# A change to a kernel

A Trainium2 kernel in Tile. Each change is traced through the code before it is run; then its result is given, and at the end why.

## The inputs

From the reference program:

~~~python
D_MODEL = 1024
BATCH = 1
SEQ = 256
DEPTH = 2
RMS_EPS = 1e-6
D_FF = 2816
SSD_WIDTH = D_MODEL
SSD_HEADDIM = 64
SSD_HEADS = SSD_WIDTH // SSD_HEADDIM
SSD_GROUPS = 2
SSD_HPG = SSD_HEADS // SSD_GROUPS
SSD_STATE = 128
SSD_CONV = 5
SSD_CHUNK = 128
SSD_XBC = SSD_WIDTH + 2 * SSD_GROUPS * SSD_STATE
MLA_HEADS = 8
MLA_Q_LORA = D_MODEL // 4
MLA_KV_LORA = D_MODEL // 8
MLA_NOPE = 64
MLA_ROPE = 32
MLA_QK = MLA_NOPE + MLA_ROPE
MLA_V = 64
MLA_WIDTH = MLA_HEADS * MLA_V
ROPE_BASE = 10000.0
ATTN_BLOCK = 128
CONV_WIDTH = D_MODEL // 2
CONV_GROUPS = 8
CONV_K = 3
D_MIX = SSD_WIDTH + MLA_WIDTH + CONV_WIDTH
IN_SIZES = (SSD_WIDTH, SSD_XBC, 2 * SSD_HEADS, MLA_Q_LORA, MLA_KV_LORA, MLA_ROPE, CONV_WIDTH, CONV_WIDTH, CONV_WIDTH)
D_IN = SSD_WIDTH + SSD_XBC + 2 * SSD_HEADS + MLA_Q_LORA + MLA_KV_LORA + MLA_ROPE + 3 * CONV_WIDTH
kernel_name = 'hybrid_ssd_mla_conv_macaron_encoder'
~~~

The reference program's inputs, by name, type and shape:

~~~text
x: float32 [1, 256, 1024]
positions: int32 [1, 256]
ffn1_norm: float32 [2, 1024]
ffn1_w_gate: float32 [2, 1024, 2816]
ffn1_w_up: float32 [2, 1024, 2816]
ffn1_w_down: float32 [2, 2816, 1024]
mix_norm: float32 [2, 1024]
w_in: float32 [2, 1024, 4544]
ssd_conv_w: float32 [2, 5, 1536]
ssd_conv_b: float32 [2, 1536]
ssd_dt_bias: float32 [2, 2, 16]
ssd_a_log: float32 [2, 2, 16]
ssd_d: float32 [2, 16]
ssd_norm: float32 [2, 1024]
mla_q_norm: float32 [2, 256]
mla_w_uq: float32 [2, 256, 768]
mla_kv_norm: float32 [2, 128]
mla_w_ukv: float32 [2, 128, 1024]
mla_q_head_norm: float32 [2, 96]
mla_k_head_norm: float32 [2, 96]
mla_out_norm: float32 [2, 512]
conv_w: float32 [2, 3, 512]
conv_out_norm: float32 [2, 512]
w_out: float32 [2, 2048, 1024]
ffn2_norm: float32 [2, 1024]
ffn2_w_gate: float32 [2, 1024, 2816]
ffn2_w_up: float32 [2, 1024, 2816]
ffn2_w_down: float32 [2, 2816, 1024]
~~~

## The kernel

This version passes the check below. Parts that the changes do not touch are left out, as marked.

~~~python
import math
from contextlib import ExitStack
import concourse.bass as bass
import concourse.tile as tile
from concourse import mybir
from concourse._compat import with_exitstack
from concourse.masks import make_identity
F32 = mybir.dt.float32
F32R = mybir.dt.float32r
I32 = mybir.dt.int32
AF = mybir.ActivationFunctionType
ALU = mybir.AluOpType
AX = mybir.AxisListType
PSUM = bass.MemoryType.PSUM
P = 128
D = 1024
S = 256
NT = S // P
KT = D // P
DEPTH = 2
FF = 2816
EPS = 1e-6
H = 16
HD = 64
NH = 8
QK = 96
HALF = 16
OFF_Z, OFF_XBC, OFF_DT = 0, 1024, 2560
OFF_CH, OFF_CB, OFF_CC = 3008, 3520, 4032
TQ = 448
MAGIC = 12582912.0
BF16 = mybir.dt.bfloat16
AHEAD_DMA, AHEAD_SPLIT = 2, 2
WB, NT2, NT1 = 6, 15, 13
ORDER = [('x', 4), ('c', 0), ('u', 0), ('x', 5), ('x', 1), ('c', 1), ('x', 3), ('x', 0), ('x', 2), ('c', 2), ('c', 3), ('c', 4), ('z', 3), ('c', 5), ('z', 1), ('z', 2)]
SIDE = {'latents': 4, 'cb': 9, 'decays': 6, 'f3': 17, 'qT': 12, 'kT': 13, 'xs0': 18, 'xs1': 22, 'mla': 14, 'mla_b': 1, 'mla_c': 2, 'st': 26, 'mla_out': 23, 'mla_end': 29, 'conv_out': 28, 'conv_end': 30, 'ssd': 18, 'ssd_b': 4, 'end0': 31, 'turn0': 36, 'end1': 40, 'turn1': 42}
POOL_FFN, POOL_MIX = [0, 1, 2, 3, 4, 6], [2, 3, 11, 12, 14, 16, 17, 20, 21, 22, 23, 25, 26, 27, 32, 34, 36, 38, 39, 40, 41, 42, 45, 49]
FREE_FFN, FREE_MIX = [], [4, 5]
GROUP = 2
PRE, GET_N, GET_KT = 4, 1, 7
WARM, X_AT, TURN_AT, RS_GATE, POOL_FIRST, SCALE_ACT = 6, 0, (1, 0), 2, [], [0, 2]
POOL_SUMS = [9, 10, 12]
KC = -0.703952253
KA, KB, KK = 10.0 / (3.0 * KC ** 2), 5.0 / KC ** 4, 0.375 * KC ** 5
@with_exitstack
def trunk(ctx: ExitStack, tc: tile.TileContext, I: dict, out: bass.AP):
    nc = tc.nc
    V, A, T, G = nc.vector, nc.scalar, nc.tensor, nc.gpsimd
    const = ctx.enter_context(tc.tile_pool(name="const", bufs=1))
    par = ctx.enter_context(tc.tile_pool(name="par", bufs=1))
    res = ctx.enter_context(tc.tile_pool(name="res", bufs=1))
    rawp = ctx.enter_context(tc.tile_pool(name="raw", bufs=3))
    whi = ctx.enter_context(tc.tile_pool(name="whi", bufs=WB))
    wlo = ctx.enter_context(tc.tile_pool(name="wlo", bufs=WB))
    t2k = ctx.enter_context(tc.tile_pool(name="t2k", bufs=NT2))
    t1k = ctx.enter_context(tc.tile_pool(name="t1k", bufs=NT1))
    ykp = ctx.enter_context(tc.tile_pool(name="yk", bufs=4))
    b4p = ctx.enter_context(tc.tile_pool(name="b4", bufs=6))
    mixp = ctx.enter_context(tc.tile_pool(name="mix", bufs=1))
    sm = ctx.enter_context(tc.tile_pool(name="sm", bufs=8))
    psp = ctx.enter_context(tc.tile_pool(name="ps", bufs=8, space=PSUM))
    uid = [0]
    def nm(s):
        uid[0] += 1
        return f"{s}{uid[0]}"
    def bank():
        return psp.tile([P, 512], F32, tag="ps", name=nm("ps"))
    def t2():
        return t2k.tile([P, 512], F32, tag="t2", name=nm("t2"))
    def t2r():
        return t2k.tile([P, 512], F32R, tag="t2", name=nm("t2r"))
    def t1():
        return t1k.tile([P, S], F32, tag="t1", name=nm("t1"))
    def small(n, dt=F32):
        if n <= 8:
            return sm.tile([P, 8], dt, tag="s8", name=nm("sm"), bufs=48)[:, :n]
        return sm.tile([P, 64], dt, tag="s64", name=nm("sm"))[:, :n]
    idle = const.tile([P, P], BF16, name="idle")
    V.memset(idle, 0.0)
    pw = bank()
    for _ in range(WARM):
        T.matmul(pw, idle, idle.unsqueeze(1).to_broadcast([P, 4, P]), start=True, stop=True)
    x = res.tile([P, NT, D], F32, name="x")
    def load_x(t):
        for c in range(2):
            cs = slice(c * 512, (c + 1) * 512)
            nc.sync.dma_start(out=x[:, t, cs], in_=I["x"][0, t * P:(t + 1) * P, cs])
    load_x(0)
    ident = const.tile([P, P], F32, name="ident")
    make_identity(nc, ident)
    def tri(name, op, mult):
        t = const.tile([P, P], F32, name=name)
        G.memset(t, 1.0)
        G.affine_select(out=t, in_=t, compare_op=op, fill=0.0, base=0,
                        pattern=[[-mult, P]], channel_multiplier=mult)
        return t
    SL = tri("SL", ALU.is_gt, 1)
    LI = tri("LI", ALU.is_ge, 1)
    SU = tri("SU", ALU.is_gt, -1)
    UI = tri("UI", ALU.is_ge, -1)
    identb = const.tile([P, P], BF16, name="identb")
    A.activation(out=identb, in_=ident, func=AF.Copy)
    neg = const.tile([P, 2, P], BF16, name="neg")
    sel = const.tile([P, 32], BF16, name="sel")
    inv = const.tile([P, HALF], F32, name="inv")
    def derived_constants():
        for d, m in enumerate((UI, LI)):
            behind(V.tensor_scalar(out=neg[:, d, :], in0=m, scalar1=-1.0, scalar2=1e30, op0=ALU.add, op1=ALU.mult), st["recent"])
        s2 = small(32)
        behind(V.tensor_tensor(out=s2, in0=ident[:, 0:32], in1=ident[:, 32:64], op=ALU.add), st["recent"])
        behind(V.tensor_tensor(out=sel, in0=s2, in1=ident[:, 64:96], op=ALU.add), st["recent"])
        for i in range(HALF):
            G.memset(inv[:, i:i + 1], float(10000.0 ** (-i / HALF)))
    def columns(l, name, dma, srcs, width=P):
        rows = t2()[:, :width]
        n = 0
        at = {}
        for key, src in srcs:
            m = src.shape[0]
            behind(dma.dma_start(out=rows[n:n + m, :], in_=src), st["split_pool"])
            at[key] = n
            n += m
        def turn():
            ps = bank()
            T.transpose(ps[:width, :n], rows[:n, :], ident[:n, :n])
            pt = par.tile([width, n], F32, name=f"{name}{l}")
            V.tensor_copy(pt, ps[:width, :n])
            for key, n0 in at.items():
                params[l][key] = lambda i=0, n0=n0: pt[:, n0 + i:n0 + i + 1]
            return pt, at
        return turn
    def chunks(a):
        return a.rearrange("(c p) -> c p", p=P)
    def load_params(l, dma):
# ... lines 135 to 142 left out
        br = par.tile([P, 144], F32, name=f"br{l}")
        o = 0
        for key, src in (("gq", I["mla_q_head_norm"][l, 64:QK]), ("gk", I["mla_k_head_norm"][l, 64:QK]),
                         ("dtb", I["ssd_dt_bias"][l].rearrange("a b -> (a b)")),
                         ("al", I["ssd_a_log"][l].rearrange("a b -> (a b)")), ("d", I["ssd_d"][l])):
            m = src.shape[0]
            behind(dma.dma_start(out=br[:, o:o + m], in_=src.partition_broadcast(P)), st["split_pool"])
            prm[key] = br[:, o:o + m]
            o += m
        def turn():
            pt, at = turn_pt()
            for n0, n1, c in ((at["cw"], at["cw"] + 72, 0.5), (at["mn"], at["mn"] + 8, KK), (at["mx"], at["mx"] + 16, KK)):
                behind(V.tensor_scalar(out=pt[:, n0:n1], in0=pt[:, n0:n1], scalar1=c, scalar2=None, op0=ALU.mult),
                       st["recent"])
            hd, _ = turn_hd()
            behind(V.tensor_scalar(out=hd[:64, 0:1], in0=hd[:64, 0:1], scalar1=float(QK) ** -0.5, scalar2=None,
                                   op0=ALU.mult), st["recent"])
            G.memset(hd[64:QK, :], 1.0)
            behind(V.tensor_scalar(out=prm["gq"], in0=prm["gq"], scalar1=float(QK) ** -0.5, scalar2=None, op0=ALU.mult),
                   st["recent"])
        return turn
    specs = []
    def cols(w, l, c0, n):
        return w[l, :, c0:c0 + n].rearrange("(k p) f -> p k f", p=P)
    def add(ap, shape, units):
        specs.append((ap, shape, units))
    two = [(slice(None), slice(0, P)), (slice(None), slice(P, 256))]
    kk = [(slice(0, 4), slice(None)), (slice(4, 8), slice(None))]
    rr = [(slice(0, 1), slice(None)), (slice(1, 2), slice(None))]
    def rows2(ap):
        add(ap.rearrange("(k p) f -> p k f", p=P), (2, D), rr)
    def spec_ffn(l, n):
        wg, wu, wd = I[f"{n}_w_gate"], I[f"{n}_w_up"], I[f"{n}_w_down"]
        def gu(j):
            add(cols(wg, l, j * 256, 256), (KT, 256), kk if j == 0 else two)
            add(cols(wu, l, j * 256, 256), (KT, 256), kk if j == 0 else two)
        nj = FF // 256
        for j in range(nj):
            gu(j)
            if j > 0:
                rows2(wd[l, (j - 1) * 256:j * 256, :])
        rows2(wd[l, FF - 256:FF, :])
    def spec_mix(l):
        w = I["w_in"]
        for q in range(2):
            add(w[l, q * 512:(q + 1) * 512, OFF_DT:OFF_DT + TQ].rearrange("(k p) f -> p k f", p=P),
                (4, TQ), [(slice(0, 2), slice(None)), (slice(2, 4), slice(None))])
        add(cols(w, l, OFF_Z, 256), (KT, 256), kk)
        for kind, i in ORDER:
            if kind == "x":
                add(cols(w, l, OFF_XBC + i * 256, 256), (KT, 256), two)
            elif kind == "c":
                add(cols(w, l, (OFF_CC, OFF_CH, OFF_CB)[i % 3] + i // 3 * 256, 256), (KT, 256), two)
            elif kind == "z":
                add(cols(w, l, OFF_Z + i * 256, 256), (KT, 256), kk)
            else:
                add(I["mla_w_uq"][l].rearrange("(k p) f -> p k f", p=P), (2, 768), rr)
                add(I["mla_w_ukv"][l].rearrange("(k p) f -> p k f", p=P), (1, 1024),
                    [(slice(0, 1), slice(None))])
        for c in (6, 7, 4, 5, 0, 1, 2, 3):
            rows2(I["w_out"][l, c * 256:(c + 1) * 256, :])
    pool_units, free_units = set(), set()
    for l in range(DEPTH):
        for n in ("ffn1", "mix", "ffn2"):
            first = sum(len(s[2]) for s in specs)
            if n == "mix":
                spec_mix(l)
            else:
                spec_ffn(l, n)
            if not first:
                pool_units.update(POOL_FIRST)
            if first:
                pool_units.update(first + i for i in (POOL_MIX if n == "mix" else POOL_FFN))
                free_units.update(first + i for i in (FREE_MIX if n == "mix" else FREE_FFN))
    raws, units, splits = {}, {}, {}
    st = {"dma": 0, "unit": 0, "use": 0, "pool": pool_units.__contains__, "gate_act": None, "gate_dve": None, "split_pool": None, "recent": None, "turned": None}
    flat = [(c, u) for c, s in enumerate(specs) for u in range(len(s[2]))]
    def issue_dma(c):
        ap, (a, b), _ = specs[c]
        r = rawp.tile([P, 2048], F32, tag="raw", name=nm("raw"))
        v = r[:, :a * b].rearrange("p (a b) -> p a b", b=b)
        raws[c] = v
        if c > 1:
            nc.sync.dma_start(out=v, in_=ap)
            return
        for q in range(2):
            nc.sync.dma_start(out=v[:, q * 4:q * 4 + 4], in_=ap[:, q * 4:q * 4 + 4])
            if c == 0 and q == X_AT:
                load_x(1)
    def issue_split(i):
        c, u = flat[i]
        while st["dma"] <= min(c + AHEAD_DMA, len(specs) - 1):
            issue_dma(st["dma"])
            st["dma"] += 1
        sa, sb = specs[c][2][u]
        src = raws[c][:, sa, sb]
        _, a, b = src.shape
        hi = whi.tile([P, 1024], F32R, tag="whi", name=nm("whi"))[:, :a * b].rearrange("p (a b) -> p a b", b=b)
        lo = wlo.tile([P, 1024], F32R, tag="wlo", name=nm("wlo"))[:, :a * b].rearrange("p (a b) -> p a b", b=b)
        i_hi = A.activation(out=hi, in_=src, func=AF.Copy)
        E = G if st["pool"](i) else V
        i_lo = E.tensor_tensor(out=lo, in0=src, in1=hi.bitcast(F32), op=ALU.subtract)
        if i not in free_units:
            behind(i_hi, st["gate_act"])
            behind(i_lo, st["gate_dve"])
        splits[i] = i_hi
        if E is G:
            st["split_pool"] = i_lo
        units[i] = (hi, lo)
    def behind(ins, gate):
        if gate is not None and ins.ins.engine == gate.ins.engine:
            tc.add_manual_dep(ins.ins, gate.ins.name,
                              mybir.DependencyInfo(mybir.DependencyClass.NoSync, mybir.DependencyReason.DATA),
                              reason="behind the norm")
    params = [{}, {}]
    turn_f1 = columns(0, "f1", nc.scalar, [("f1", chunks(I["ffn1_norm"][0]))])
    def prefetch(n):
        while st["unit"] <= min(st["use"] + n, len(flat)) - 1:
            issue_split(st["unit"])
            st["unit"] += 1
    def next_unit():
        prefetch(1 + AHEAD_SPLIT)
        i = st["use"]
        st["use"] += 1
        return units.pop(i)
    def rsqrt_guess(m, n):
        i1 = small(n, I32)
        y = small(n)
        V.tensor_scalar(out=i1, in0=m.bitcast(I32), scalar1=1, scalar2=None,
                        op0=ALU.logical_shift_right)
        V.tensor_scalar(out=y.bitcast(I32), in0=i1, scalar1=-1.0, scalar2=float(0x5F1FFFF9),
                        op0=ALU.mult, op1=ALU.add)
        u = mul_sq(y, m, n)
        y1 = small(n)
        V.scalar_tensor_tensor(out=y1, in0=u, scalar=2.38924456, in1=y, op0=ALU.subtract, op1=ALU.mult)
        return y1
    def mul_sq(y, m, n):
        u = small(n)
        if n == 1:
            V.scalar_tensor_tensor(out=u, in0=y, scalar=m, in1=y, op0=ALU.mult, op1=ALU.mult)
        else:
            t = small(n)
            V.tensor_tensor(out=t, in0=y, in1=y, op=ALU.mult)
            V.tensor_tensor(out=u, in0=t, in1=m, op=ALU.mult)
        return u
    def rsqrt(m, n):
        y = rsqrt_guess(m, n)
        u = mul_sq(y, m, n)
        w, r = small(n), small(n)
        V.scalar_tensor_tensor(out=w, in0=u, scalar=-KA, in1=u, op0=ALU.add, op1=ALU.mult)
        V.scalar_tensor_tensor(out=r, in0=w, scalar=KB, in1=y, op0=ALU.add, op1=ALU.mult)
        return r
    def mean_rsqrt(ss, n, width):
        m = small(n)
        V.tensor_scalar(out=m, in0=ss, scalar1=1.0 / width, scalar2=EPS, op0=ALU.mult, op1=ALU.add)
        return rsqrt(m, n)
    def pool_stt(out, in0, scalar, in1, op0, op1):
        G.tensor_scalar(out=out, in0=in0, scalar1=scalar, scalar2=None, op0=op0)
        G.tensor_tensor(out=out, in0=out, in1=in1, op=op1)
# ... lines 302 to 306 left out
        V.tensor_scalar(out=e, in0=dm.bitcast(I32), scalar1=23, scalar2=None, op0=ALU.logical_shift_right)
        V.tensor_scalar(out=m, in0=dm.bitcast(I32), scalar1=0x7FFFFF, scalar2=0x3F800000,
                        op0=ALU.bitwise_and, op1=ALU.bitwise_or)
# ... lines 310 to 312 left out
        V.reciprocal(out=rc, in_=rc)
# ... lines 314 to 318 left out
    def artanh_ratio(s_, z_, n, k):
        G.tensor_tensor(out=z_, in0=s_, in1=s_, op=ALU.mult)
        q_ = small(n)
        G.tensor_scalar(out=q_, in0=z_, scalar1=1.0 / (2 * k + 1), scalar2=None, op0=ALU.mult)
        for j in range(k - 1, 0, -1):
            q1 = small(n)
            pool_stt(out=q1, in0=q_, scalar=1.0 / (2 * j + 1), in1=z_, op0=ALU.add, op1=ALU.mult)
            q_ = q1
        w = small(n)
        pool_stt(out=w, in0=q_, scalar=1.0, in1=s_, op0=ALU.add, op1=ALU.mult)
        return w
    def split_evac(hi, lo, ps):
        A.activation(out=hi, in_=ps, func=AF.Copy)
        V.tensor_tensor(out=lo, in0=ps, in1=hi.bitcast(F32), op=ALU.subtract)
    def split_scaled(items):
        for hi, lo, ps, g in items:
            st["turned"] = A.activation(out=hi, in_=ps, func=AF.Copy, scale=g)
        for hi, lo, ps, g in items:
            V.scalar_tensor_tensor(out=lo, in0=ps, scalar=g, in1=hi.bitcast(F32), op0=ALU.mult, op1=ALU.subtract)
    def mm3(o, sh, sl, mh, ml, start, stop):
        T.matmul(o, sh, mh, start=start, stop=False)
        T.matmul(o, sh, ml, start=False, stop=False)
        T.matmul(o, sl, mh, start=False, stop=stop)
    def tsl(t):
        return slice(t * P, (t + 1) * P)
    def new_h():
        return res.tile([P, KT, 2, S], F32R, tag="h", name=nm("h"))
    def inv_rms(t, gate=None):
        ss = small(2)
        junk = t2()
        for c in range(2):
            st["gate_act"] = A.activation(out=junk, in_=x[:, t, c * 512:(c + 1) * 512], func=AF.Square,
                                          accum_out=ss[:, c:c + 1])
            behind(st["gate_act"], gate)
        m0, m = small(1), small(1)
        V.tensor_scalar(out=m0, in0=ss[:, 0:1], scalar1=1.0 / D, scalar2=EPS, op0=ALU.mult, op1=ALU.add)
        V.scalar_tensor_tensor(out=m, in0=ss[:, 1:2], scalar=1.0 / D, in1=m0, op0=ALU.mult, op1=ALU.add)
        return rsqrt(m, 1)
    def turned(h, t, src, gain):
        for q in range(4):
            ps = bank()
            for k in range(2):
                T.transpose(ps[:, tsl(k)], src(q)[:, tsl(k)], ident)
            split_scaled([(h[:, kt, 0, tsl(t)], h[:, kt, 1, tsl(t)], ps[:, tsl(kt % 2)], gain(kt))
                          for kt in (q * 2, q * 2 + 1)])
    class Norm:
        raw = False
        def __init__(self, gain):
            self.gain, self.xn, self.h = gain, {}, None
        def ready(self, t):
            r = inv_rms(t)
            self.xn[t] = [t1() for _ in range(4)]
            for q, xn in enumerate(self.xn[t]):
                src = x[:, t, q * S:(q + 1) * S]
                if q in SCALE_ACT:
                    A.activation(out=xn, in_=src, func=AF.Copy, scale=r)
                else:
                    st["gate_dve"] = V.tensor_scalar(out=xn, in0=src, scalar1=r, scalar2=None, op0=ALU.mult)
        def get(self, t):
            if t in self.xn:
                if self.h is None:
                    self.h = new_h()
                turned(self.h, t, self.xn.pop(t).__getitem__, self.gain)
            return self.h
    class RawNorm:
        raw = True
        def __init__(self, gain):
            self.gain, self.dg, self.h, self.n = gain, [], new_h(), 0
        def get(self, t):
            if t == self.n:
                turned(self.h, t, lambda q: x[:, t, q * S:(q + 1) * S], self.gain)
                self.n += 1
            return self.h
        def rs(self, t):
            r = inv_rms(t, splits[RS_GATE])
            rs, dg = small(1), t1()[:, :P]
            V.tensor_scalar(out=dg, in0=ident, scalar1=r, scalar2=KK, op0=ALU.mult, op1=ALU.mult)
            V.tensor_scalar(out=rs, in0=r, scalar1=KK, scalar2=None, op0=ALU.mult)
            self.dg.append(dg)
            return rs
        def rows(self):
            ps = bank()[:, :S]
            for t in range(NT):
                T.matmul(ps[:, tsl(t)], SL, self.dg[t], start=True, stop=False)
                T.matmul(ps[:, tsl(t)], UI, self.dg[t], start=False, stop=True)
            f = b4p.tile([P, D], F32, tag="b4", name="rows")[:, :S]
            A.activation(out=f, in_=ps, func=AF.Copy)
            return f
    class Store:
        @staticmethod
        def ready(t):
            for c in range(2):
                cs = slice(c * 512, (c + 1) * 512)
                nc.sync.dma_start(out=out[0, tsl(t), cs], in_=x[:, t, cs])
        @staticmethod
        def get(t):
            pass
    def acc_tiles():
        return [[bank() for _ in range(2)] for _ in range(NT)]
    def down(acc, t, yh, yl, w, first):
        wh, wl = w
        for c in range(2):
            cs = slice(c * 512, (c + 1) * 512)
            T.matmul(acc[t][c], yh[:, tsl(t)], wh[:, 0, cs], start=first, stop=False)
            T.matmul(acc[t][c], yh[:, tsl(t)], wl[:, 0, cs], start=False, stop=False)
        for c in range(2):
            cs = slice(c * 512, (c + 1) * 512)
            T.matmul(acc[t][c], yl[:, tsl(t)], wh[:, 0, cs], start=False, stop=False)
    def finish(acc, tail, scale, nxt):
        for t in range(NT):
            todo = [(i, c) for i in range(len(tail)) for c in range(2)]
            if nxt is Store:
                todo.sort(key=lambda ic: ic[1])
            for n, (i, c) in enumerate(todo):
                if t == 1 and n == len(todo) - GET_N:
                    nxt.get(0)
                yh, yl, (wh, wl) = tail[i]
                cs = slice(c * 512, (c + 1) * 512)
                mm3(acc[t][c], yh[:, tsl(t)], yl[:, tsl(t)], wh[:, 0, cs], wl[:, 0, cs], False, i == len(tail) - 1)
                if i == len(tail) - 1:
                    V.scalar_tensor_tensor(out=x[:, t, cs], in0=acc[t][c], scalar=scale, in1=x[:, t, cs],
                                           op0=ALU.mult, op1=ALU.add)
            nxt.ready(t)
            prefetch(PRE)
    def gate_up(pg, pu, a):
        sg = t1()
        behind(A.activation(out=sg, in_=pg, func=AF.Silu), st["turned"])
        V.tensor_tensor(out=a, in0=pu, in1=sg, op=ALU.mult)
    def gate_up_rows(pg, pu, a, r):
        sg = t1()
        A.activation(out=sg, in_=pg, func=AF.Silu, scale=r)
        V.scalar_tensor_tensor(out=a, in0=pu, scalar=r, in1=sg, op0=ALU.mult, op1=ALU.mult)
    def gate_up_cols(pg, pu, a, r):
        g, sg, u = t1(), t1(), t1()
        V.tensor_tensor(out=g, in0=pg, in1=r, op=ALU.mult)
        V.tensor_tensor(out=u, in0=pu, in1=r, op=ALU.mult)
        A.activation(out=sg, in_=g, func=AF.Silu)
        st["recent"] = V.tensor_tensor(out=a, in0=u, in1=sg, op=ALU.mult)
    def ffn(norm, scale, nxt, beside={}):
        nj = FF // 256
        acts = []
        def act_split(src):
            ar = t2r()
            split_evac(ar[:, :S], ar[:, S:], src)
            acts.append((ar[:, :S], ar[:, S:]))
        gu, first, pp = [], [], {}
        for t, i in ((0, 0), (1, 0), (0, 1), (1, 1)) if norm.raw else ((0, 0), (0, 1), (1, 0), (1, 1)):
            h = norm.get(t)
            if t == 0:
                gu.append([next_unit(), next_unit()])
            un = gu[i]
            if norm.raw and (t, i) == (0, 1):
                rs = [norm.rs(q) for q in range(NT)]
            pd = pp[t, i] = bank()[:, :S]
            tokens_mm(pd, h, t, lambda kt: (un[kt // 4][0][:, kt % 4, :], un[kt // 4][1][:, kt % 4, :]),
                      (lambda: norm.get(1)) if t == 0 and i == (0 if norm.raw else 1) else None,
                      0 if norm.raw else GET_KT)
            if i == 1:
                a = t1()
                if norm.raw:
                    gate_up_rows(pp[t, 0], pd, a, rs[t])
                else:
                    gate_up(pp[t, 0], pd, a)
                first.append(a)
        def turn():
            pT = bank()
            for j in range(2):
                for t in range(NT):
                    T.transpose(pT[:, j * S + t * P:j * S + (t + 1) * P], first[t][:, tsl(j)], ident)
            for j in range(2):
                act_split(pT[:, j * S:(j + 1) * S])
        acc = None
        for jj in range(1, nj):
            if jj in beside:
                beside[jj]()
            p = {}
            for which in range(2):
                for s in range(2):
                    wh, wl = next_unit()
                    p[which, s] = bank()[:, :S]
                    for kt in range(KT):
                        mm3(p[which, s], wh[:, kt, :], wl[:, kt, :], h[:, kt, 0, :], h[:, kt, 1, :],
                            kt == 0, kt == KT - 1)
                    if jj == 1 and (which, s) == TURN_AT:
                        turn()
                        factor = norm.rows() if norm.raw else None
            for s in range(2):
                a = t1()
                if norm.raw:
                    gate_up_cols(p[0, s], p[1, s], a, factor)
                else:
                    gate_up(p[0, s], p[1, s], a)
                act_split(a)
            if jj == 1:
                acc = acc_tiles()
            if jj < nj - 1:
                for j in (jj * 2 - 2, jj * 2 - 1):
                    w = next_unit()
                    for t in range(NT):
                        down(acc, t, *acts[j], w, j == 0)
        tail = [(*acts[(nj - 2) * 2 + i], next_unit()) for i in range(4)]
        finish(acc, tail, scale, nxt)
    def tokens_mm(pd, h, t, w, before=None, at=KT - 2):
        for k0 in range(0, KT, GROUP):
            ws = []
            for kt in range(k0, k0 + GROUP):
                if kt == at and before:
                    before()
                wh, wl = w(kt)
                ws.append(wh)
                T.matmul(pd, h[:, kt, 0, tsl(t)], wh, start=kt == 0, stop=False)
                T.matmul(pd, h[:, kt, 0, tsl(t)], wl, start=False, stop=False)
            for kt, wh in enumerate(ws, k0):
                T.matmul(pd, h[:, kt, 1, tsl(t)], wh, start=False, stop=kt == KT - 1)
    cos = const.tile([P, NT, HALF], F32, name="cos")
    sin = const.tile([P, NT, HALF], F32, name="sin")
    def rope_tables():
        posi = const.tile([P, NT], I32, name="posi")
        nc.gpsimd.dma_start(out=posi, in_=I["positions"].rearrange("b (t p) -> p (b t)", p=P))
        pos = const.tile([P, NT], F32, name="pos")
        behind(V.tensor_copy(pos, posi), st["recent"])
        c1, c2 = 6.28125, 0.0019350051879882812
        c3 = 2 * math.pi - c1 - c2
        for t in range(NT):
            ang = small(HALF)
            V.tensor_scalar(out=ang, in0=inv, scalar1=pos[:, t:t + 1], scalar2=None, op0=ALU.mult)
            for dst, turn, shift in ((sin, 0.0, 0.0), (cos, 0.25, math.pi / 2)):
                k0, k = small(HALF), small(HALF)
                V.tensor_scalar(out=k0, in0=ang, scalar1=1.0 / (2 * math.pi), scalar2=turn,
                                op0=ALU.mult, op1=ALU.add)
                V.tensor_scalar(out=k0, in0=k0, scalar1=MAGIC, scalar2=None, op0=ALU.add)
# ... lines 550 to 558 left out
                A.activation(out=dst[:, t, :], in_=r3, func=AF.Sin)
    def transpose_split(srcs, dst, gain):
        for q in range(2):
            ps = bank()
            for k in range(2):
                for t in range(NT):
                    c = (q * 2 + k) * P
                    T.transpose(ps[:, k * S + t * P:k * S + (t + 1) * P], srcs[t][:, c:c + P], ident)
            split_scaled([(dst[:, c, 0, :], dst[:, c, 1, :], ps[:, c % 2 * S:(c % 2 + 1) * S], gain(c))
                          for c in (q * 2, q * 2 + 1)])
    def new_yT():
        return ykp.tile([P, 4, 2, S], F32R, tag="yk", name=nm("yT"))
    def v3(a):
        return a.rearrange("p (t c) -> p t c", t=NT)
    def g3(a):
        return a.rearrange("p (h f) -> p h f", h=8)
    def hb(a):
        return a.unsqueeze(2).to_broadcast([P, 8, 64])
    def mixer(l, norm, nxt):
        prm = params[l]
        def col(key, i=0):
            return prm[key](i)
        S_ = {}
        tq, un = [], []
        def tq_unit(kt):
            if kt // 2 == len(un):
                un.append(next_unit())
            return un[kt // 2][0][:, kt % 2, :], un[kt // 2][1][:, kt % 2, :]
        sz = []
        def z_unit(c, t, before_last=None):
            if t == 0:
                S_["z"] = [next_unit(), next_unit()]
            if len(sz) <= t:
                sz.append(b4p.tile([P, D], F32, tag="b4", name=nm("sz")))
            zu = S_["z"]
            ps = bank()[:, :S]
            tokens_mm(ps, h, t, lambda kt: (zu[kt // 4][0][:, kt % 4, :], zu[kt // 4][1][:, kt % 4, :]),
                      before_last)
            th = t1()
            A.activation(out=th, in_=ps, func=AF.Tanh, scale=0.5)
            V.scalar_tensor_tensor(out=sz[t][:, c * S:(c + 1) * S], in0=th, scalar=1.0, in1=ps, op0=ALU.add, op1=ALU.mult)
        for t in range(NT):
            h = norm.get(t)
            ps = bank()[:, :TQ]
            tokens_mm(ps, h, t, tq_unit)
            tt = t2()[:, :TQ]
            A.activation(out=tt, in_=ps, func=AF.Copy)
            tq.append(tt)
            z_unit(0, t, (lambda: norm.get(1)) if t == 0 else None)
        latT = []
        ssl = small(4)
        ms = small(4)
        for t in range(NT):
            for k, (a, b) in enumerate(((32, 288), (288, 416))):
                sq = t1()[:, :b - a]
                A.activation(out=sq, in_=tq[t][:, a:b], func=AF.Square, accum_out=ssl[:, t * 2 + k:t * 2 + k + 1])
                V.tensor_scalar(out=ms[:, t * 2 + k:t * 2 + k + 1], in0=ssl[:, t * 2 + k:t * 2 + k + 1],
                                scalar1=1.0 / (b - a), scalar2=EPS, op0=ALU.mult, op1=ALU.add)
        rl = rsqrt(ms, 4)
        qln, kln = t2(), t1()
        for t in range(NT):
            V.tensor_scalar(out=qln[:, t * S:(t + 1) * S], in0=tq[t][:, 32:288], scalar1=rl[:, t * 2:t * 2 + 1],
                            scalar2=KK, op0=ALU.mult, op1=ALU.mult)
            V.tensor_scalar(out=kln[:, tsl(t)], in0=tq[t][:, 288:416], scalar1=rl[:, t * 2 + 1:t * 2 + 2],
                            scalar2=KK, op0=ALU.mult, op1=ALU.mult)
        ea = small(64)[:, :32]
        A.activation(out=ea, in_=prm["al"], func=AF.Exp)
        V.tensor_scalar(out=ea[:, 0:16], in0=ea[:, 0:16], scalar1=-1.0, scalar2=None, op0=ALU.mult)
# ... lines 627 to 630 left out
        V.scalar_tensor_tensor(out=ax, in0=xr, scalar=-1.0, in1=xr, op0=ALU.mult, op1=ALU.max)
        A.activation(out=e, in_=ax, func=AF.Exp, scale=-1.0)
        G.tensor_scalar(out=dd, in0=e, scalar1=2.0, scalar2=None, op0=ALU.add)
        V.reciprocal(out=rc, in_=dd)
# ... lines 635 to 637 left out
        dt = mixp.tile([P, NT, 32], F32, tag="dt", name=nm("dt"))
        pool_stt(out=dt, in0=v3(lg), scalar=2.0, in1=v3(mx), op0=ALU.mult, op1=ALU.add)
        dA = mixp.tile([P, NT, 32], F32, tag="dA", name=nm("dA"))
        G.tensor_tensor(out=dA, in0=dt, in1=ea.unsqueeze(1).to_broadcast([P, NT, 32]), op=ALU.mult)
        chan = {}
        def xbc_unit(ct):
            wh, wl = next_unit()
            ps = bank()[:, :S]
            for kt in range(KT):
                mm3(ps, wh[:, kt, :], wl[:, kt, :], h[:, kt, 0, :], h[:, kt, 1, :], kt == 0, kt == KT - 1)
            ac = t1()
            st["gate_act"] = A.activation(out=ac, in_=ps, func=AF.Identity, scale=col("cw", 24 + ct), bias=col("cb", ct))
            for k in (0, 1, 3, 4):
                sh = k - 2
                o0, o1 = max(0, -sh), S - max(0, sh)
                st["gate_dve"] = V.scalar_tensor_tensor(
                    out=ac[:, o0:o1], in0=ps[:, o0 + sh:o1 + sh], scalar=col("cw", k * 12 + ct),
                    in1=ac[:, o0:o1], op0=ALU.mult, op1=ALU.add)
            th = t1()
            A.activation(out=th, in_=ac, func=AF.Tanh)
            V.scalar_tensor_tensor(out=th, in0=th, scalar=1.0, in1=ac, op0=ALU.add, op1=ALU.mult)
            chan[ct] = th
        def decays():
            psd = bank()
            pF = psd[:, 0:96].rearrange("p (t c) -> p t c", t=NT)
            T.matmul(pF[:, :, 0:16], UI, dA[:, :, 0:16], start=True, stop=True)
            T.matmul(pF[:, :, 16:32], SU, dA[:, :, 16:32], start=True, stop=True)
            T.matmul(psd[:, 32:48], SL, dA[:, 0, 0:16], start=True, stop=True)
            T.matmul(psd[:, 80:96], LI, dA[:, 0, 16:32], start=True, stop=True)
            dec = S_["dec"] = mixp.tile([P, 64], F32, tag="dec", name=nm("dec"))
            A.activation(out=dec[:, 0:32], in_=psd[:, 32:64], func=AF.Exp)
            A.activation(out=dec[:, 32:64], in_=psd[:, 64:96], func=AF.Exp, scale=-1.0)
            pF = pF[:, :, 0:32]
            nF = S_["nF"] = mixp.tile([P, NT, 32], F32, tag="nF", name=nm("nF"))
            V.scalar_tensor_tensor(out=nF, in0=pF, scalar=-1.0, in1=v3(log_pos(dt.rearrange("p t c -> p (t c)"), 64)),
                                   op0=ALU.mult, op1=ALU.add)
            F3 = S_["F3"] = mixp.tile([P, NT, 96], BF16, tag="F3", name=nm("F3"))
# ... lines 675 to 680 left out
        def f3_transpose():
            ps = psp.tile([P, 1024], BF16, tag="ps", name=nm("psb"))
            for t in range(NT):
                T.transpose(ps[:96, tsl(t)], S_["F3"][:, t, :], identb)
            F3T = mixp.tile([96, S], BF16, tag="F3T", name=nm("F3T"))
            A.activation(out=F3T, in_=ps[:96, :S], func=AF.Copy)
            S_["F3T"] = F3T
        def latents():
            for c in range(3):
                ps = bank()[:, :S]
                for t in range(NT):
                    src = qln[:, t * S + c * P:t * S + (c + 1) * P] if c < 2 else kln[:, tsl(t)]
                    T.transpose(ps[:, tsl(t)], src, ident)
                r = t2r()
                split_scaled([(r[:, :S], r[:, S:], ps, col("qn", c))])
                latT.append((r[:, :S], r[:, S:]))
        def cb_products():
            psc, psb = bank(), bank()
            for g in range(2):
                for t in range(NT):
                    q = (g * 2 + t) * P
                    T.matmul(psc[:, q:q + P], chan[8 + g][:, tsl(t)], chan[10 + g][:, tsl(t)], start=True, stop=True)
                    T.transpose(psb[:, q:q + P], chan[8 + g][:, tsl(t)], ident)
            S_["cb"], S_["Bn"] = t2(), t2()
            A.activation(out=S_["cb"], in_=psc, func=AF.Copy)
            A.activation(out=S_["Bn"], in_=psb, func=AF.Copy)
        def x_tokens(g):
            for t in range(NT):
                if g == 0:
                    S_["xs", t] = b4p.tile([P, D], F32, tag="b4", name=nm("xs"))
                ps = bank()
                for k in range(4):
                    T.transpose(ps[:, tsl(k)], chan[g * 4 + k][:, tsl(t)], ident)
                A.activation(out=S_["xs", t][:, g * 512:(g + 1) * 512], in_=ps, func=AF.Copy)
        qk, vv = {}, []
        def mla_project():
# ... lines 717 to 719 left out
            for t in range(NT):
                qt = b4p.tile([P, D], F32, tag="b4", name=nm("q"))[:, :768]
# ... lines 722 to 728 left out
                kt_ = b4p.tile([P, D], F32, tag="b4", name=nm("k"))[:, :768]
# ... lines 730 to 748 left out
            V.tensor_scalar(out=S_["rs"], in0=mean_rsqrt(ssq, 32, QK), scalar1=KK, scalar2=None, op0=ALU.mult)
            for t in range(NT):
                mla_rope(t)
        def rope_gains():
            for key in ("q", "k"):
                g = prm["g" + key]
                tab = S_["tab", key] = mixp.tile([P, 4, NT, HALF], F32, tag="tab" + key, name=nm("tab"))
                for j, (fn, o) in enumerate(((cos, 0), (sin, HALF), (sin, 0), (cos, HALF))):
                    G.tensor_tensor(out=tab[:, j], in0=fn, in1=g[:, o:o + HALF].unsqueeze(1).to_broadcast([P, NT, HALF]), op=ALU.mult)
# ... lines 758 to 773 left out
        def mla_transpose(key):
            hi, lo = qkT[key] = [ykp.tile([P, 4, 512], F32R, tag="yk", name=nm("qkT")) for _ in range(2)]
            for hp in range(4):
                ps = bank()
                for i in range(2):
                    for t in range(NT):
                        T.transpose(ps[:QK, i * S + t * P:i * S + (t + 1) * P], qk[key, t][:, hp * 2 + i, :], ident)
                split_scaled([(hi[:QK, hp, :], lo[:QK, hp, :], ps[:QK, :], prm["cg" + key]())])
        pr_ = {}
        def mla_scores(hh):
            if hh == 0:
                S_["sums"] = mixp.tile([P, NT, NH], F32, tag="sums", name=nm("sums"))
# ... lines 786 to 799 left out
        def mla_turn(hh):
            ps = bank()
            for q in range(4):
                T.transpose(ps[:, tsl(q)], pr_[hh][:, tsl(q)], ident)
            pr_[hh] = t2()
            A.activation(out=pr_[hh], in_=ps, func=AF.Copy)
        def mla_values(hh):
            if hh == 0:
                S_["po"] = [bank() for _ in range(NT)]
            for t in range(NT):
                for kt in range(NT):
                    T.matmul(S_["po"][t][:, hh * 64:(hh + 1) * 64], pr_[hh][:, tsl(t * 2 + kt)],
                             vv[kt][:, hh, :], start=kt == 0, stop=kt == NT - 1)
            del pr_[hh]
# ... lines 814 to 830 left out
        def mla_end():
            yT["mla"] = new_yT()
            transpose_split(S_["on"], yT["mla"], lambda k: col("mn", k))
        un = {}
# ... lines 835 to 866 left out
        def conv_end():
            yT["cv"] = new_yT()
            transpose_split(S_["yn"], yT["cv"], lambda k: col("cn", k))
        o1 = {}
        def ssd_states(t):
            d0, dcol = (0, 0) if t == 0 else (16, 32)
            w = small(16)
            V.tensor_tensor(out=w, in0=dt[:, t, d0:d0 + 16], in1=S_["dec"][:, dcol:dcol + 16], op=ALU.mult)
            S_["xdd"] = []
            for g in range(2):
                xd = t2()
                V.tensor_tensor(out=g3(xd), in0=g3(S_["xs", t][:, g * 512:(g + 1) * 512]), in1=hb(w[:, g * 8:g * 8 + 8]), op=ALU.mult)
                S_["xdd"].append(xd)
        def ssd_states2(t):
            S_["st"] = []
            for g in range(2):
                ps = bank()
                T.matmul(ps, S_["Bn"][:, tsl(g * 2 + t)], S_["xdd"][g], start=True, stop=True)
                stt = t2()
                A.activation(out=stt, in_=ps, func=AF.Copy)
                S_["st"].append(stt)
        def ssd_states3(t):
            t1_ = 1 - t
            ecol = 16 if t == 0 else 48
            o = o1[t1_] = b4p.tile([P, D], F32, tag="b4", name=nm("o1"))
            for g in range(2):
                gs = slice(g * 512, (g + 1) * 512)
                ps = bank()
                T.matmul(ps, chan[10 + g][:, tsl(t1_)], S_["st"][g], start=True, stop=True)
                V.tensor_tensor(out=g3(o[:, gs]), in0=g3(ps), in1=hb(S_["dec"][:, ecol + g * 8:ecol + g * 8 + 8]), op=ALU.mult)
                sk = t2()
                G.tensor_tensor(out=g3(sk), in0=g3(S_["xs", t1_][:, gs]), in1=hb(prm["d"][:, g * 8:g * 8 + 8]), op=ALU.mult)
                V.tensor_tensor(out=o[:, gs], in0=o[:, gs], in1=sk, op=ALU.add)
        Ms = {}
        def ssd_decay(hh):
# ... lines 902 to 908 left out
            E = t2()
# ... lines 910 to 913 left out
            M = t1()
# ... lines 915 to 917 left out
        def ssd_head(hh):
            g, i = hh // 8, hh % 8
            if i == 0:
                S_["py", g] = [bank() for _ in range(NT)]
            M = Ms.pop(hh)
            for t in range(NT):
                T.matmul(S_["py", g][t][:, i * 64:(i + 1) * 64], M[:, tsl(t)], S_["xs", t][:, hh * 64:(hh + 1) * 64],
                         start=True, stop=True)
# ... lines 926 to 930 left out
                V.tensor_tensor(out=o, in0=o, in1=S_["py", g][t], op=ALU.add)
# ... lines 932 to 938 left out
        def ssd_turn(g):
            yT["ssd", g] = new_yT()
            transpose_split(S_["src", g], yT["ssd", g], lambda k: col("sn", g * 4 + k))
        acc = []
        def out_unit(key, k):
            if not acc:
                acc.extend(acc_tiles())
            w = next_unit()
            for t in range(NT):
                down(acc, t, yT[key][:, k, 0, :], yT[key][:, k, 1, :], w, key == "cv" and k == 0)
# ... lines 949 to 960 left out
        def at(i, f, *args):
            side.setdefault(i, []).append(lambda: f(*args))
# ... lines 963 to 997 left out
    def loads():
        later.append(load_params(0, nc.gpsimd))
        turn_f = columns(1, "f1", nc.gpsimd, [("f1", chunks(I["ffn1_norm"][1]))])
        later.append(load_params(1, nc.gpsimd))
        def turn():
            pt, _ = turn_f()
            behind(V.tensor_scalar(out=pt, in0=pt, scalar1=KK, scalar2=None, op0=ALU.mult), st["recent"])
        later.append(turn)
    def setup():
        derived_constants()
        for f in later:
            f()
        rope_tables()
    order = ctx.enter_context(tc.manual_schedule(engines={mybir.EngineType.PE}))
    turn_f1()
    norm = RawNorm(lambda k: params[0]["f1"](k))
# ... lines 1014 to 1016 left out
        norm = nxt
        nxt = Norm(lambda k, l=l: params[l]["f2"](k))
        mixer(l, norm, nxt)
        norm = nxt
# ... lines 1021 to 1026 left out
_INS = ['x', 'positions', 'ffn1_norm', 'ffn1_w_gate', 'ffn1_w_up', 'ffn1_w_down', 'mix_norm', 'w_in',
# ... lines 1028 to 1031 left out
def kernel(**inputs):
# ... lines 1033 to 1037 left out
    for name in _INS:
        a = _np.ascontiguousarray(inputs[name])
        arrays[f"in_{name}"] = a
        aps[name] = nc.dram_tensor(f"in_{name}", a.shape, mybir.dt.from_np(a.dtype), kind="ExternalInput").ap()
    out = nc.dram_tensor("out", (1, S, D), F32, kind="ExternalOutput").ap()
# ... lines 1043 to 1047 left out
~~~

## The check

Each version is built for the chip and then run in the instruction-level simulator with its race detector on. The run must end, and the outputs must be finite and agree with the reference within bounds. A version can fail by a data race, a semaphore race, a deadlock, NaN or inf, wrong values, a read of memory that it has not written, or a refusal by the build. The simulator fills memory that was never written with NaN and refuses most reads of bytes that still belong to an earlier tile. Tile gives a tile its slot at its first write; tiles of one tag take their slots in the order in which the code first writes them, while other ready work may be reordered; a deadlock over slots is found when the kernel is built. The race detector takes semaphore waits and drains, with what follows from them, as order. Queue order serves between TensorE's matmuls and transposes, except in the row-tile case below; on another engine it does not order a compute instruction's write after an earlier compute instruction's read, whatever the distance. It also counts as data races, when nothing orders them, two engines on one PSUM bank and 32-partition quadrant, reads included; two matmuls from different row tiles of one tiling mode into one bank and quadrant; and two Pool instructions in which different Q7 cores both read or both write the same 16 partitions, the cores being counted from each operand's start partition. A wait on an engine's compute instruction covers its earlier compute instructions. Most reads of SBUF or PSUM bytes last written under another tensor's name are refused, padding included.

## Change 1, to the kernel above

~~~diff
--- before.py
+++ after.py
@@ -32,13 +32,15 @@
 BF16 = mybir.dt.bfloat16
 AHEAD_DMA, AHEAD_SPLIT = 2, 2
 WB, NT2, NT1 = 6, 15, 13
+GROUPS = [(f, 512) for f in range(0, 2560, 512)] + [(2560, 256)]
 ORDER = [('x', 4), ('c', 0), ('u', 0), ('x', 5), ('x', 1), ('c', 1), ('x', 3), ('x', 0), ('x', 2), ('c', 2), ('c', 3), ('c', 4), ('z', 3), ('c', 5), ('z', 1), ('z', 2)]
 SIDE = {'latents': 4, 'cb': 9, 'decays': 6, 'f3': 17, 'qT': 12, 'kT': 13, 'xs0': 18, 'xs1': 22, 'mla': 14, 'mla_b': 1, 'mla_c': 2, 'st': 26, 'mla_out': 23, 'mla_end': 29, 'conv_out': 28, 'conv_end': 30, 'ssd': 18, 'ssd_b': 4, 'end0': 31, 'turn0': 36, 'end1': 40, 'turn1': 42}
 POOL_FFN, POOL_MIX = [0, 1, 2, 3, 4, 6], [2, 3, 11, 12, 14, 16, 17, 20, 21, 22, 23, 25, 26, 27, 32, 34, 36, 38, 39, 40, 41, 42, 45, 49]
 FREE_FFN, FREE_MIX = [], [4, 5]
 GROUP = 2
 PRE, GET_N, GET_KT = 4, 1, 7
-WARM, X_AT, TURN_AT, RS_GATE, POOL_FIRST, SCALE_ACT = 6, 0, (1, 0), 2, [], [0, 2]
+TURN_J, TAIL = 2, 6
+WARM, X_AT, RS_GATE, POOL_FIRST, SCALE_ACT = 6, 0, 2, [], [0, 2]
 POOL_SUMS = [9, 10, 12]
 KC = -0.703952253
 KA, KB, KK = 10.0 / (3.0 * KC ** 2), 5.0 / KC ** 4, 0.375 * KC ** 5
@@ -169,19 +171,26 @@
     two = [(slice(None), slice(0, P)), (slice(None), slice(P, 256))]
     kk = [(slice(0, 4), slice(None)), (slice(4, 8), slice(None))]
     rr = [(slice(0, 1), slice(None)), (slice(1, 2), slice(None))]
+    rr2 = [(slice(0, 2), slice(None)), (slice(2, 4), slice(None))]
     def rows2(ap):
         add(ap.rearrange("(k p) f -> p k f", p=P), (2, D), rr)
     def spec_ffn(l, n):
         wg, wu, wd = I[f"{n}_w_gate"], I[f"{n}_w_up"], I[f"{n}_w_down"]
-        def gu(j):
-            add(cols(wg, l, j * 256, 256), (KT, 256), kk if j == 0 else two)
-            add(cols(wu, l, j * 256, 256), (KT, 256), kk if j == 0 else two)
-        nj = FF // 256
-        for j in range(nj):
-            gu(j)
-            if j > 0:
-                rows2(wd[l, (j - 1) * 256:j * 256, :])
-        rows2(wd[l, FF - 256:FF, :])
+        def gu(f0, n):
+            for w in (wg, wu):
+                if n == 512:
+                    for q in range(2):
+                        add(w[l, q * 512:(q + 1) * 512, f0:f0 + n].rearrange("(k p) f -> p k f", p=P), (4, n), rr2)
+                else:
+                    add(cols(w, l, f0, n), (KT, n), kk)
+        for i, (f0, n) in enumerate(GROUPS):
+            gu(f0, n)
+            if i > 0:
+                p0, pn = GROUPS[i - 1]
+                for f in range(p0, p0 + pn, 256):
+                    rows2(wd[l, f:f + 256, :])
+        for f in range(f0, f0 + n, 256):
+            rows2(wd[l, f:f + 256, :])
     def spec_mix(l):
         w = I["w_in"]
         for q in range(2):
@@ -226,7 +235,7 @@
             nc.sync.dma_start(out=v, in_=ap)
             return
         for q in range(2):
-            nc.sync.dma_start(out=v[:, q * 4:q * 4 + 4], in_=ap[:, q * 4:q * 4 + 4])
+            nc.sync.dma_start(out=v[:, q * a // 2:(q + 1) * a // 2], in_=ap[:, q * a // 2:(q + 1) * a // 2])
             if c == 0 and q == X_AT:
                 load_x(1)
     def issue_split(i):
@@ -383,7 +392,7 @@
     class RawNorm:
         raw = True
         def __init__(self, gain):
-            self.gain, self.dg, self.h, self.n = gain, [], new_h(), 0
+            self.gain, self.h, self.n = gain, new_h(), 0
         def get(self, t):
             if t == self.n:
                 turned(self.h, t, lambda q: x[:, t, q * S:(q + 1) * S], self.gain)
@@ -391,19 +400,9 @@
             return self.h
         def rs(self, t):
             r = inv_rms(t, splits[RS_GATE])
-            rs, dg = small(1), t1()[:, :P]
-            V.tensor_scalar(out=dg, in0=ident, scalar1=r, scalar2=KK, op0=ALU.mult, op1=ALU.mult)
+            rs = small(1)
             V.tensor_scalar(out=rs, in0=r, scalar1=KK, scalar2=None, op0=ALU.mult)
-            self.dg.append(dg)
             return rs
-        def rows(self):
-            ps = bank()[:, :S]
-            for t in range(NT):
-                T.matmul(ps[:, tsl(t)], SL, self.dg[t], start=True, stop=False)
-                T.matmul(ps[:, tsl(t)], UI, self.dg[t], start=False, stop=True)
-            f = b4p.tile([P, D], F32, tag="b4", name="rows")[:, :S]
-            A.activation(out=f, in_=ps, func=AF.Copy)
-            return f
     class Store:
         @staticmethod
         def ready(t):
@@ -440,83 +439,79 @@
                                            op0=ALU.mult, op1=ALU.add)
             nxt.ready(t)
             prefetch(PRE)
-    def gate_up(pg, pu, a):
-        sg = t1()
-        behind(A.activation(out=sg, in_=pg, func=AF.Silu), st["turned"])
-        V.tensor_tensor(out=a, in0=pu, in1=sg, op=ALU.mult)
-    def gate_up_rows(pg, pu, a, r):
-        sg = t1()
-        A.activation(out=sg, in_=pg, func=AF.Silu, scale=r)
-        V.scalar_tensor_tensor(out=a, in0=pu, scalar=r, in1=sg, op0=ALU.mult, op1=ALU.mult)
-    def gate_up_cols(pg, pu, a, r):
-        g, sg, u = t1(), t1(), t1()
-        V.tensor_tensor(out=g, in0=pg, in1=r, op=ALU.mult)
-        V.tensor_tensor(out=u, in0=pu, in1=r, op=ALU.mult)
-        A.activation(out=sg, in_=g, func=AF.Silu)
-        st["recent"] = V.tensor_tensor(out=a, in0=u, in1=sg, op=ALU.mult)
     def ffn(norm, scale, nxt, beside={}):
-        nj = FF // 256
-        acts = []
-        def act_split(src):
-            ar = t2r()
-            split_evac(ar[:, :S], ar[:, S:], src)
-            acts.append((ar[:, :S], ar[:, S:]))
-        gu, first, pp = [], [], {}
-        for t, i in ((0, 0), (1, 0), (0, 1), (1, 1)) if norm.raw else ((0, 0), (0, 1), (1, 0), (1, 1)):
-            h = norm.get(t)
-            if t == 0:
-                gu.append([next_unit(), next_unit()])
-            un = gu[i]
-            if norm.raw and (t, i) == (0, 1):
-                rs = [norm.rs(q) for q in range(NT)]
-            pd = pp[t, i] = bank()[:, :S]
-            tokens_mm(pd, h, t, lambda kt: (un[kt // 4][0][:, kt % 4, :], un[kt // 4][1][:, kt % 4, :]),
-                      (lambda: norm.get(1)) if t == 0 and i == (0 if norm.raw else 1) else None,
-                      0 if norm.raw else GET_KT)
-            if i == 1:
-                a = t1()
-                if norm.raw:
-                    gate_up_rows(pp[t, 0], pd, a, rs[t])
-                else:
-                    gate_up(pp[t, 0], pd, a)
-                first.append(a)
-        def turn():
-            pT = bank()
-            for j in range(2):
-                for t in range(NT):
-                    T.transpose(pT[:, j * S + t * P:j * S + (t + 1) * P], first[t][:, tsl(j)], ident)
-            for j in range(2):
-                act_split(pT[:, j * S:(j + 1) * S])
-        acc = None
-        for jj in range(1, nj):
-            if jj in beside:
-                beside[jj]()
-            p = {}
-            for which in range(2):
-                for s in range(2):
-                    wh, wl = next_unit()
-                    p[which, s] = bank()[:, :S]
-                    for kt in range(KT):
-                        mm3(p[which, s], wh[:, kt, :], wl[:, kt, :], h[:, kt, 0, :], h[:, kt, 1, :],
-                            kt == 0, kt == KT - 1)
-                    if jj == 1 and (which, s) == TURN_AT:
-                        turn()
-                        factor = norm.rows() if norm.raw else None
-            for s in range(2):
-                a = t1()
-                if norm.raw:
-                    gate_up_cols(p[0, s], p[1, s], a, factor)
-                else:
-                    gate_up(p[0, s], p[1, s], a)
-                act_split(a)
-            if jj == 1:
+        rs = None
+        y, acc = [], []
+        def project(h, ps, n, which):
+            per = 1024 // n
+            for u in range(KT // per):
+                w = held.setdefault(u, None) or next_unit()
+                held[u] = w
+                for t in which:
+                    for k in range(0, per, 2):
+                        for i in (k, k + 1):
+                            kt = u * per + i
+                            T.matmul(ps[t], h[:, kt, 0, tsl(t)], w[0][:, i, :], start=kt == 0, stop=False)
+                            T.matmul(ps[t], h[:, kt, 0, tsl(t)], w[1][:, i, :], start=False, stop=False)
+                        for i in (k, k + 1):
+                            kt = u * per + i
+                            T.matmul(ps[t], h[:, kt, 1, tsl(t)], w[0][:, i, :], start=False, stop=kt == KT - 1)
+        def gated(pg, pu, t, n):
+            sg, a = t2()[:, :n], t2()[:, :n]
+            if norm.raw:
+                A.activation(out=sg, in_=pg, func=AF.Silu, scale=rs[t])
+                st["recent"] = V.scalar_tensor_tensor(out=a, in0=pu, scalar=rs[t], in1=sg, op0=ALU.mult, op1=ALU.mult)
+            else:
+                behind(A.activation(out=sg, in_=pg, func=AF.Silu), st["turned"])
+                V.tensor_tensor(out=a, in0=pu, in1=sg, op=ALU.mult)
+            return a
+        def turn(a, n):
+            for f in range(0, n, 256):
+                ps = bank()
+                for j in range(2):
+                    for t in range(NT):
+                        T.transpose(ps[:, j * S + t * P:j * S + (t + 1) * P], a[t][:, f + j * P:f + (j + 1) * P], ident)
+                hi, lo = t2r(), t2r()
+                split_evac(hi, lo, ps)
+                y.extend((hi[:, j * S:(j + 1) * S], lo[:, j * S:(j + 1) * S]) for j in range(2))
+        done = 0
+        for g, (f0, n) in enumerate(GROUPS):
+            if g in beside:
+                beside[g]()
+            pg, pu = [bank()[:, :n] for _ in range(NT)], None
+            h = norm.get(0)
+            held = {}
+            if g == 0 and not norm.raw:
+                project(h, pg, n, [0])
+                norm.get(1)
+                project(h, pg, n, [1])
+            else:
+                prefetch(1 + AHEAD_SPLIT)
+                norm.get(1)
+                project(h, pg, n, range(NT))
+            if g == 0 and norm.raw:
+                rs = [norm.rs(t) for t in range(NT)]
+            pu = [bank()[:, :n] for _ in range(NT)]
+            held = {}
+            project(h, pu, n, range(NT))
+            a = [gated(pg[t], pu[t], t, n) for t in range(NT)]
+            if g == 0:
+                turn(a, n)
                 acc = acc_tiles()
-            if jj < nj - 1:
-                for j in (jj * 2 - 2, jj * 2 - 1):
+            else:
+                last = g == len(GROUPS) - 1
+                n_before = GROUPS[g - 1][1] // P
+                keep = TAIL - n // P if last else 0
+                for j in range(n_before - keep):
+                    if j == TURN_J:
+                        turn(a, n)
                     w = next_unit()
                     for t in range(NT):
-                        down(acc, t, *acts[j], w, j == 0)
-        tail = [(*acts[(nj - 2) * 2 + i], next_unit()) for i in range(4)]
+                        down(acc, t, *y[done], w, done == 0)
+                    done += 1
+                if n_before - keep <= TURN_J:
+                    turn(a, n)
+        tail = [(*y[i], next_unit()) for i in range(done, len(y))]
         finish(acc, tail, scale, nxt)
     def tokens_mm(pd, h, t, w, before=None, at=KT - 2):
         for k0 in range(0, KT, GROUP):
~~~

### Trace

1. The hunks in order.
 - Constants: `GROUPS` (five widths of 512, one of 256), `TURN_J, TAIL = 2, 6`; `TURN_AT` is dropped.
 - `spec_ffn`: gate/up loads become (4, 512) tiles cut by `rr2`, the last group (8, 256) cut by `kk`; down rows lag one group.
 - `issue_dma`: the halves of loads 0 and 1 follow `a`.
 - `RawNorm`: `dg` and `rows` go, with their t1, b4 and PSUM tiles.
 - `ffn`: gate and up always give tokens on partitions. Banks are `pg`, `pu`, `acc`, and those of `turn`; tag t2 takes `sg`, `a`, `hi`, `lo`; units are kept in `held`; the tail grows from 4 to 6 units.

2. Weight order. For group 0 the specs are gate q0, q1 and up q0, q1: 8 units. Groups 1 to 4 add 8 units plus two `rows2` (4 units). Group 5 has 4 units, then 4 for group 4's rows, then 2 for rows 2560 to 2815. The total is 44 + 22 = 66, the old total, so the pool-unit offsets keep their phase. Does the loop variable `n` spoil the name used in `I[f"{n}_w_gate"]`? Those lookups precede the loop, and `gu` has its own `n`.

3. Consumption. `project` at n = 512 has `per = 2`, four units; at 256, `per = 4`, two units. In group 1, `n_before` = 4 and `keep` = 0: units pair with `y[0..3]`. Groups 2 to 4 take `done` to 16. In group 5 `keep = 6 - 2 = 4`, the down loop has zero trips, `turn` runs once by `n_before - keep <= TURN_J`, and `y` reaches 5·4 + 2 = 22. The tail is `y[16..21]` with six units. This matches the spec order exactly.

4. DMA halves. For c = 0, a = 4: `q * a // 2` gives 0:2 and 2:4. The old 0:4 and 4:8 would overrun here; the new ones cover all four k blocks. Raw size 4·512 = 2048 fits the tile; each split is 2·512 = 1024 elements, the hi/lo tile size.

5. Arithmetic of `project`. Stationary `h[:, kt, 0, tsl(t)]` is [K, 128 tokens], moving `w[0][:, i, :]` is [K, n]; the result is [tokens, n]. The first matmul into `ps[t]` is kt = 0 with start, the last is kt = 7 of the low part with stop. The two t chains are interleaved: can one start clear the other's bits? Each `bank()` is its own 2 KiB bank, and the Trainium skill's PSUM page confines the clear to the bank of the output. N = 512 fp32 fills one bank exactly. The question closes.

6. Raw scaling. Tokens lie on partitions, so `scale=rs[t]` is the per-token factor, and `rs` holds r·KK. Silu(rs·pg), then pu·rs·sg, is the intended product; no column factor is needed, so removing `rows` loses nothing. `rs` is written after the first gate project and before the first `gated`. `splits[2]` exists by then, because units 0 to 5 have been issued. The operands are legal: pu is the only PSUM input of the V instruction.

7. `turn`. For f = 0 and 256 it writes all 512 columns of a bank from `a[t][:, f + j*P:...]` at `j*S + t*P`. `split_evac` then fills both [P, 512] tiles completely; each y entry is a [P, 256] slice holding feature block f/128 + j for both token tiles. `down` reads `yh[:, tsl(t)]`, which matches. A reads the bank for `hi`, and V reads the same bank but needs `hi`, so the two are ordered. For n = 256 there is one trip.

8. PSUM slots. In group 1 `pg` 2 + `pu` 2 + `acc` 4 = 8, all slots. `turn` at j = 2 needs two more. Can the PE block for ever? The slots of `pg` free when Silu has read them, those of `pu` when V has; neither needs later PE work. Group 2's `pg` likewise waits for evacuations of an earlier bank. In `finish`, `get(0)` at t = 1 needs four banks while two of `acc` are held. No cycle.

9. t2 slots, 15. At `gated` in group 1: y of group 0 takes 4, sg and a take 4. At the `turn` of j = 2 the first hi/lo pair and both `sg` are free: 2 + 2 + 4 new = 8. The printed `loads` show rows tiles from `columns`: two for each `load_params` (`turn_pt`, `turn_hd`) and one for f1, five in all; then 4 + 5 + 4 = 13 at `gated` and 13 after `turn`. Both fit.

10. Weight slots, `WB` = 6. In a plain norm's group 0, units 0 to 3 are held across `norm.get(1)`, and `next_unit` has issued through unit 5: six, exactly full. Unit 6 comes with the first up unit, whose slot frees in the second project, already ahead on the PE. That closes.

11. The tail. Six units are held and prefetch asks for two more before `finish`: eight against six. Does that lock? The seventh split needs tail unit 0 released, which happens after t = 1, i = 0. The matmuls up to there read acc, y and tail splits, all issued earlier; `get(0)` comes at n = 11, after i = 0, and its A and V work carries no `behind` on those splits. Raw tiles: the load for the next phase's c + 2 waits for c − 1, whose splits are tail units 4 and 5, already granted. At the end of t = 0, `prefetch(4)` adds two more, waiting on tail units 2 and 3, freed in t = 1. With other ready work free to pass, no cycle results.

12. State and names. `held` and `rs` are closure cells of `ffn`, set before each call; `setdefault(u, None) or next_unit()` fetches once and reuses. `norm.get(1)` in later groups returns `h`: RawNorm has n = 2, Norm has popped `xn`. `st["recent"]` is set in raw groups before `setup` can need it; a None is skipped. The rs tiles now live to group 5 but occupy two of 48 slots.

13. The `beside` keys stand in left-out lines. The loop now offers 0 to 5 instead of 1 to 10; a key above 5 would never run its step. The printed lines do not decide this.

14. Weighing. No definite fault is found. The riskiest new access is the next phase's split into a tail weight slot, closed by `todo` using tail unit 0 at t = 1 before `nxt.get(0)`. The remaining doubt is the unseen `beside` keys. The forecast is a pass.

Verdict before the run: it passes the check (chance of passing: 80 in 100).

### Result

The version passed the check.

## Why change 1 passed

A near version produced NaN or inf:

~~~text
NonfiniteError: ps11_169 has 16384 nan elements, 100%
~~~

From that version to this one:

~~~diff
--- before.py
+++ after.py
@@ -487,4 +487,5 @@
                 project(h, pg, n, [1])
             else:
+                prefetch(1 + AHEAD_SPLIT)
                 norm.get(1)
                 project(h, pg, n, range(NT))
~~~

The weakest place is the second half of `x`. `load_x(0)` is emitted at the start, but `load_x(1)` stands only inside `issue_dma`, under `if c == 0 and q == X_AT`, and so is emitted with the first weight load, which `prefetch` brings about through `issue_split`. In the raw group 0 path, `norm.get(1)` transposes `x[:, 1, ...]`. In this version `prefetch(1 + AHEAD_SPLIT)`, here `prefetch(3)`, comes first: it issues units 0 to 2 and, with the first, `issue_dma(0)` and `load_x(1)`. Tile then sees a write before the read and orders the transposes after that DMA.

The near version lacks that line. Its `norm.get(1)` is traced before any `next_unit()` in `project`, so the transposes read bytes not yet written, which the simulator fills with NaN.

The message fits. Counting `nm` names in the printed lines gives 1 for `pw`, 2 for the f1 rows, 3 for its transpose bank, 4 for `h`, 5 and 6 for `pg`, 7 to 10 for `get(0)`; `ps11` is the first bank of `get(1)`, and 16384 is one 128 by 128 transpose.

In the earlier kernel `gu.append([next_unit(), next_unit()])` ran before `norm.get(1)`. The rule, write emitted before read, comes from the code and the check's NaN fill.

On a chip. No chip run of this version is shown, and a pass in the simulator leaves that open.

The trace in hindsight. The forecast was right, but the access that decides the case was not examined. Step 4 treated the halves of `issue_dma` without the `load_x(1)` beside them, and step 12 looked at `norm.get(1)` only in later groups. Step 14 put the greatest risk at "a tail weight slot"; the near version's run shows that one missing `prefetch` before `norm.get(1)` breaks the kernel instead. Step 9 leaned on left-out lines for the rows tiles of `load_params`, step 12 on the unseen timing of `setup`, and step 11 on reordering of ready work. The pass settles the slot doubts of steps 8 to 11 for this build, and that the unseen `beside` keys of step 13 do not spoil the checked outputs.

To carry over. When a change moves a read ahead of weight fetching, check whether the tile's load is emitted as a side effect of that fetching, as `load_x(1)` is inside `issue_dma`, and that the fetch still precedes the first read in the code.
